# A change to a kernel

A Trainium2 kernel in raw Bass. Each change is traced through the code before it is run; then its result is given, and at the end why.

## The inputs

From the reference program:

~~~python
D_MODEL = 1024
BATCH = 1
SEQ = 256
DEPTH = 2
N_HEADS = 16
QK_NOPE_DIM = 64
QK_ROPE_DIM = 32
QK_DIM = QK_NOPE_DIM + QK_ROPE_DIM
V_HEAD_DIM = 64
Q_LORA_RANK = 384
KV_LORA_RANK = 256
ROPE_THETA = 10000.0
Q_BLOCK = 128
HYENA_WIDTH = 1024
HYENA_ORDER = 2
SHORT_CONV_WIDTH = 3
FILTER_EMB_DIM = 33
FILTER_HIDDEN = 64
DECAY_TARGET = 1e-2
FAST_DECAY_PCT = 0.3
SLOW_DECAY_PCT = 1.5
N_EXPERTS = 16
EC_CAPACITY_FACTOR = 2
EXPERT_FF = 1408
N_BRANCHES = 2
RMS_EPS = 1e-6
COL_Q = 0
COL_KV = COL_Q + Q_LORA_RANK
COL_KROPE = COL_KV + KV_LORA_RANK
COL_HYENA = COL_KROPE + QK_ROPE_DIM
COL_GATE = COL_HYENA + (HYENA_ORDER + 1) * HYENA_WIDTH
IN_COLS = COL_GATE + N_BRANCHES * D_MODEL
kernel_name = "hybrid_mla_hyena_ec_moe_encoder"
~~~

The reference program's inputs, by name, type and shape:

~~~text
x: float32 [1, 256, 1024]
norm1_w: float32 [2, 1024]
w_in: float32 [2, 1024, 5792]
q_a_norm_w: float32 [2, 384]
w_q_b: float32 [2, 384, 1536]
kv_a_norm_w: float32 [2, 256]
w_kv_b: float32 [2, 256, 2048]
q_norm_w: float32 [2, 96]
k_norm_w: float32 [2, 96]
short_conv_w: float32 [2, 3, 3072]
short_conv_b: float32 [2, 3072]
filt_w1: float32 [2, 33, 64]
filt_b1: float32 [2, 64]
filt_freq1: float32 [2, 64]
filt_w2: float32 [2, 64, 64]
filt_b2: float32 [2, 64]
filt_freq2: float32 [2, 64]
filt_w3: float32 [2, 64, 2048]
filt_skip: float32 [2, 2, 1024]
w_attn_branch: float32 [2, 1024, 1024]
w_hyena_branch: float32 [2, 1024, 1024]
w_out: float32 [2, 1024, 1024]
norm2_w: float32 [2, 1024]
router_w: float32 [2, 1024, 16]
expert_w_gate: float32 [2, 16, 1024, 1408]
expert_w_up: float32 [2, 16, 1024, 1408]
expert_w_down: float32 [2, 16, 1408, 1024]
~~~

## The kernel

This version passes the check below. Parts that the changes do not touch are left out, as marked.

~~~python
from contextlib import ExitStack
import concourse.bass as bass
from concourse import mybir
F32 = mybir.dt.float32
ALU = mybir.AluOpType
ACT = mybir.ActivationFunctionType
AX = mybir.AxisListType
ds = bass.ds
P = 128
D, S, DEPTH = 1024, 256, 2
SB, DB = S // P, D // P
NH, NOPE, ROPE, VD = 16, 64, 32, 64
# ... lines 13 to 91 left out
EP = 32
W_N = DB + DB * EP
def build(nc, x, vecs, fvecs, qkw_in, consts_in, decay_in, w_lat, w_q_b, units_in,
          filt12, filt3, filt3_next, w_ga, w_gbu, w_down, w_down_last, out):
    with ExitStack() as ctx:
# ... lines 97 to 114 left out
        ps_t = ctx.enter_context(nc.psum_tensor("ps", [P, 8, 512], F32))
        def bank(b, n=512, off=0, rows=P, row0=0):
            return ps_t[row0:row0 + rows, b, off:off + n]
# ... lines 118 to 154 left out
        mT = uT_t[:, 2048:4096].rearrange("p (i s) -> p i s", s=S)
# ... lines 156 to 223 left out
        tok_sum_dve w_sum_pool wout_psum xmid_dve n2_dve norm2_rms xn2_act xn2T_psum xn2T_dve xn2T_act lgT_psum lgT_dve lg_psum lmax_dve lexp_act
# ... lines 225 to 235 left out
        def _(sp):
            for L in range(DEPTH):
# ... lines 238 to 336 left out
                sp.wait_ge(s["lgT_psum"], (L + 1) * SB)
# ... lines 338 to 425 left out
        def _(pe):
            mm = nc.tensor.matmul
# ... lines 428 to 432 left out
            def unread(count):
                for _ in range(count):
                    mm(bank(7, S), late[:, 0:P], late[:, 0:S], start=True, stop=True)
            def filter_hidden(L, k):
                if k == 0:
                    pe.wait_ge(s["dft_in"], 16)
                    pe.wait_ge(s["filt_in"], 16 * (L + 1))
                    mm(bank(7, S), w12[L][0:33, 0:P], cst[0:33, C_FEAT:C_FEAT + S],
                       start=True, stop=True).then_inc(s["filt_psum"], 1)
                else:
                    pe.wait_ge(s["consts_in"], 16)
                    pe.wait_ge(s["sin_act"], 2 * L + 1)
                    mm(bank(7, S), w12[L][:, 64:64 + P], h1T[L], start=True, stop=True).then_inc(s["filt_psum"], 1)
            def filter_time(L, it):
# ... lines 447 to 452 left out
                for t in range(SB):
# ... lines 454 to 459 left out
                    m = mm(bank(t), h, w, start=True, stop=True)
# ... lines 461 to 464 left out
            def filter_spectrum(L, it, f, bank0):
# ... lines 466 to 468 left out
                for par in range(2):
                    m = mm(bank(bank0 + par, rows=NK), basis(par, f), hflt[L][it % 2][:, par], start=True, stop=True)
                m.then_inc(s["dft_psum"], 1)
            def filter_sum(L, it, b, off):
# ... lines 473 to 475 left out
                for j in range(4):
                    m = mm(bank(b, 1, off + j), habs[L][:, j * P:(j + 1) * P], ones, start=True, stop=True)
# ... lines 478 to 502 left out
            for L in range(DEPTH):
# ... lines 504 to 517 left out
                for t in range(SB):
                    for i in range(DB):
# ... lines 520 to 523 left out
                        mm(bank(4 + 2 * t, QR + ROPE), xw[:, i, t * P:(t + 1) * P], m1[:, i, 0:QR + ROPE],
                           start=i == 0, stop=i == DB - 1)
                    for i in range(DB):
                        m = mm(bank(5 + 2 * t, KVR), xw[:, i, t * P:(t + 1) * P], m1[:, i, QR + ROPE:LAT],
                               start=i == 0, stop=i == DB - 1)
                    if t == 0:
                        pe.wait_ge(s["r_dve"], L + 1)
                        for tt_ in range(SB):
                            m = mm(bank(2, P, tt_ * P), n1[:, tt_:tt_ + 1].to_broadcast([P, P]), ident, start=True, stop=True)
# ... lines 533 to 547 left out
                def half_block(b, k):
                    n, j = 1 + b // 4, b % 4
                    for i in range(4 * k, 4 * k + 4):
                        m = mm(bank(b % 2, S), unit8(L, n)[:, i, j * P:(j + 1) * P], xnT[:, i],
# ... lines 552 to 567 left out
                for g in range(6):
# ... lines 569 to 571 left out
                    for i in range(QB):
                        m = mm(bank((3 + g) % 7), latT[:, i, t * P:(t + 1) * P], m2[L][:, i, c * 512:(c + 1) * 512],
# ... lines 574 to 579 left out
                for g in range(8):
# ... lines 581 to 585 left out
                    for i in range(KVB):
                        m = mm(bank((3 + g % 6) % 7), latT[:, QB + i, t * P:(t + 1) * P], wkv[:, i, c * 512:(c + 1) * 512],
# ... lines 588 to 599 left out
                def gate_product(i, g, dst):
                    for k in range(DB):
                        m = mm(dst, unit8(L, 7 + 2 * (i // 4) + g)[:, k, i % 4 * P:(i % 4 + 1) * P], xnT[:, k],
# ... lines 603 to 611 left out
                def scores(G):
# ... lines 613 to 615 left out
                    for t in range(SB):
                        for hd in range(HEADS):
                            k = slice(NOPE * (hd % 2), NOPE * (hd % 2 + 1))
                            mm(bank(3 + hd, S, t * S), qkT[k, hd // 2, t * P:(t + 1) * P], qkT[k, hd // 2, S:2 * S],
                               start=t == 0, stop=False)
                    for t in range(SB):
                        for hd in range(HEADS):
                            k = slice(ROPE * hd, ROPE * (hd + 1))
                            m = mm(bank(3 + hd, S, t * S), qkT[k, 2, t * P:(t + 1) * P], qkT[k, 2, S:2 * S],
# ... lines 625 to 632 left out
                def values(G, pair):
# ... lines 634 to 637 left out
                    for kb in range(SB):
                        for hd in range(2):
                            m = mm(bank(7, S, rows=VD, row0=VD * hd), v_t[:, kb, (2 * g + hd) * VD:(2 * g + hd + 1) * VD],
# ... lines 641 to 686 left out
                def to_spectrum(it):
# ... lines 688 to 694 left out
                    for f in range(2):
                        for par in range(2):
                            m = mm(bank(2 * f + par, rows=NK), basis(par, f), z_t[:, c, par], start=True, stop=True)
                        m.then_inc(s["zf_psum"], 1)
                def from_spectrum(it):
# ... lines 700 to 702 left out
                    for j in range(4):
                        for par in range(2):
                            for f in range(2):
                                a = C_IF + (2 * par + f) * P
                                m = mm(bank(5 + j // 2, P, (j % 2) * S + par * P), yf[:, 2 * par + f, j * P:(j + 1) * P],
# ... lines 708 to 710 left out
                def branch(i, g):
                    c, j = i // 4, i % 4
                    n = 11 + 2 * c + g
                    if j == 0:
                        unit_arrived(L, n)
                    if i < 2 and g == 0:
                        pe.wait_ge(s["b_dve"], (L + 1) * 8)
                    elif i < 2:
                        pe.wait_ge(s["post_dve"], (L + 1) * 4 + FREE)
                    elif g == 0:
                        pe.wait_ge(s["merged_dve"], L * 8 + i - 1)
                    for k in range(DB):
                        m = mm(bank(2 * (i % 2) + 1, S, g * S), unit8(L, n)[:, k, j * P:(j + 1) * P],
                               (uT if g else aT)[:, k], start=k == 0, stop=k == DB - 1)
                    if g == 1:
                        m.then_inc(s["branch_psum"], 1)
                def own_filter(it):
                    if it < 3:
                        filter_time(0, it + 1)
                    for f in range(2):
                        filter_spectrum(0, it, f, 3 + 2 * f)
                    if it == 0:
                        pe.wait_ge(s["sig_act"], 1)
                    filter_sum(0, it, 2, 0)
                if L == 0:
                    filter_time(0, 0)
                    next_gates()
                    for it in range(3):
                        own_filter(it)
                    z_transposed(0)
                    for f in range(2):
                        filter_spectrum(0, 3, f, 3 + 2 * f)
                    z_transposed(1)
                    filter_sum(0, 3, 2, 0)
                else:
                    z_transposed(0)
                    next_gates()
                    z_transposed(1)
                next_gates()
                to_spectrum(0)
                next_gates()
                next_gates()
                to_spectrum(1)
                next_gates()
                from_spectrum(0)
                next_gates()
                z_transposed(2)
                next_gates()
                to_spectrum(2)
                next_gates()
                from_spectrum(1)
                next_gates()
                z_transposed(3)
                next_gates()
                to_spectrum(3)
                next_gates()
                from_spectrum(2)
                next_gates()
                branch(0, 0)
                next_gates()
                next_gates()
                from_spectrum(3)
                branch(1, 0)
                branch(0, 1)
                branch(1, 1)
                for i in range(2, DB):
                    branch(i, 0)
                    branch(i, 1)
                def product(b, rows, cols, k0=0, k1=4):
                    for k in range(k0, k1):
                        m = mm(bank(b), rows[:, k], cols[:, k * HW:(k + 1) * HW],
                               start=k == 0, stop=k == 3)
                    if k1 == 4:
                        m.then_inc(s["wout_psum"], 1)
                def rows_of(a, half, t):
                    return a[:, 4 * half:4 * half + 4, t * P:(t + 1) * P]
                def w_rows(n, half):
                    return unit(L, n)[:, 4 * HW * half:4 * HW * (half + 1)]
                def w_sum_ready(k):
                    pe.wait_ge(s["w_sum_pool"], L * 4 + k)
                def tok_sum_ready(k):
                    pe.wait_ge(s["tok_sum_dve"], L * 4 + k)
                def added(k):
                    pe.wait_ge(s["xmid_dve"], L * 14 + k)
                def x_transposed(t, c):
                    added(((11, 5), (12, 14))[t][c])
                    for b in (2 * c, 2 * c + 1):
# ... lines 798 to 813 stand in the diff
                       start=True, stop=True).then_inc(s["lg_psum"], 1)
                unit_arrived(L, 16)
                unit_arrived(L, 15)
                pe.wait_ge(s["sig_act"], (L + 1) * 8)
                pe.wait_ge(s["merged_dve"], L * 8 + 4)
                product(7, rows_of(mT, 0, 0), w_rows(16, 0))
                pe.wait_ge(s["merged_dve"], (L + 1) * 8)
                product(5, rows_of(mT, 1, 0), w_rows(16, 1))
                tok_sum_ready(1)
                w_sum_ready(1)
                product(6, rows_of(aT, 0, 0), wsum[0])
                tok_sum_ready(2)
                w_sum_ready(2)
                product(4, rows_of(aT, 1, 0), wsum[1])
                tok_sum_ready(3)
                added(4)
                product(7, rows_of(aT, 1, 1), w_rows(15, 1))
                pe.wait_ge(s["consts_in"], 16)
                x_transposed(0, 1)
                tok_sum_ready(4)
                w_sum_ready(3)
                added(5)
                product(5, rows_of(aT, 0, 1), w_rows(15, 0))
                x_transposed(0, 0)
# ... lines 838 to 851 stand in the diff
                    return mm(bank(4 + k), ident, x3[:, t, c * HW:(c + 1) * HW], start=True, stop=False)
                held(0)
                pe.wait_ge(s["aff_dve"], (L + 1) * SB)
                for t in range(SB):
                    m = tp(bank(0, P, t * P, rows=E), aff[:, t], ident)
                m.then_inc(s["affT_psum"], 1)
                pe.wait_ge(s["consts_in"], 16)
                for k in range(1, 4):
                    m = held(k)
                m.then_inc(s["x_held_psum"], 1)
                pe.wait_ge(s["left_dve"], L + 1)
                for t in range(SB):
                    m = tp(bank(1, E, t * E), work[:, t * P:(t + 1) * P], ident[0:E, 0:E])
                m.then_inc(s["leftT_psum"], 1)
                pe.wait_ge(s["dft_in"], 16)
                pe.wait_ge(s["picked_dve"], L + 1)
                tri = cst[:, C_TRI:C_TRI + P]
                mm(bank(0, SB * E, S), tri, picked, start=True, stop=False)
                mm(bank(0, E, S + E), ones.to_broadcast([P, P]), picked[:, 0:E], start=False,
                   stop=True).then_inc(s["rank_psum"], 1)
                def group(g, last):
                    pe.wait_ge(s["pick_dve"], L * NG + g + 1)
                    pe.wait_ge(s["xn2_act"], (L + 1) * SB)
                    pe.wait_ge(s["o_act"], L * E + g * GROUP + FREE)
                    pe.wait_ge(s["o_dve"], L * E + g * GROUP + FREE)
                    def picked_rows(b):
                        if b >= 2:
                            pe.wait_ge(s["xs_dve"], 4 * (L * NG + g) + b - 1 + FREE)
                        for i in (2 * b, 2 * b + 1):
                            for t in range(SB):
                                m = mm(bank(b % 2, P, (i % 2) * P), xn2[:, t, i * P:(i + 1) * P], pick[:, t],
                                       start=t == 0, stop=t == SB - 1)
                        m.then_inc(s["xs_psum"], 1)
                    picked_rows(0)
                    picked_rows(1)
                    if g:
                        picked_rows(2)
                        picked_rows(3)
                    for q in range(GROUP):
                        e = g * GROUP + q
                        n = L * E + e
                        def product(b, w, i):
                            for j in range(CT):
                                row, c0 = w[i], j * FT
                                if b == 3 and e == 1 and i >= DB - 2 and (i == DB - 1 or j >= 2):
                                    row, c0 = xt, (i - 1) * FF - HELD_AT + j * FT
                                elif b == 3 and e == 1 and i == DB - 3 and j < 3 and L == DEPTH - 1:
                                    row, c0 = cst, C_F + j * FT
                                m = mm(bank(b, QW[j], rows=CAP, row0=CAP * j), xs[:, i, q * CAP:(q + 1) * CAP],
                                       row[:, c0:c0 + QW[j]], start=i == 0, stop=i == DB - 1)
                            return m
                        home = int(second_home(L, e))
                        if home == 0:
                            pe.wait_ge(wga_in[0], L * 8 * E + 8 * e + 32)
                        elif L < DEPTH - 1 and e >= E - 2:
                            pe.wait_ge(wga_in[1], 8 * E + 16 * (e - E) + 96)
                        else:
                            pe.wait_ge(wga_in[1], L * (8 * E + 80) + 8 * (e - 1) + 80)
                        ahead = FILTER_STEPS[q]
                        if q == 2:
                            pe.wait_ge(s["wga_third_in"], 48 * (L + 1))
                        if L == DEPTH - 1 and last and q == GROUP - 1:
                            pe.wait_ge(s["wga_last_in"], 16)
                        pe.wait_ge(s["sil_act"], n + FREE)
                        for i in range(DB):
                            if e == 0 and i == 4:
                                picked_rows(2)
                                picked_rows(3)
                            if q == 0 and i % 2 == 0:
                                pe.wait_ge(s["xs_dve"], 4 * (L * NG + g) + i // 2 + 1 + FREE)
                            m = product(2, wg[home], i)
                            if e == 0 and i in (0, 3, 5):
                                m.then_inc(s["gate_rows"], 1)
                        m.then_inc(s["gate_done"], 1)
                        if last and L < DEPTH - 1 and ahead[0] is not None:
                            filter_ahead(L + 1, ahead[0], n)
                        pe.wait_ge(s["hid_dve"], n + FREE)
                        product(3, wu[home], 0).then_inc(s["gate_a"], 1)
                        pe.wait_ge(s["wgbu_in"], 16 * (L * E + 1 + e))
                        for i in range(1, DB):
# ... lines 932 to 937 left out
                            m = product(3, wu[home], i)
# ... lines 939 to 965 left out
                        for b in range(FB):
                            for c in range(2):
                                for j in range(len(TILES[b])):
                                    m = mm(bank(c, rows=CAP, row0=CAP * j),
# ... lines 970 to 983 left out
                def to_tokens(n, k, t, c):
                    if n - L * E < HELD:
                        mm(bank(4 + k), gselT[:, t * P:(t + 1) * P], o_sb[:, c * 512:(c + 1) * 512],
# ... lines 987 to 989 left out
                    mm(bank(6 + k % 2), gselT[:, t * P:(t + 1) * P], o_sb[:, c * 512:(c + 1) * 512],
                       start=True, stop=True).then_inc(s["y2_psum"], 1)
                def last_output(n):
                    def tiles(c, r0, r1):
                        for r in range(r0, r1):
                            b, j = r // CT, r % CT
                            m = mm(bank(5 - c % 2, QC, rows=CAP, row0=CAP * j), hT[:, b * P + CAP * j:b * P + CAP * (j + 1)],
# ... lines 997 to 999 left out
                    def quarter_to_tokens(c):
                        pe.wait_ge(s["x_dve"], n * 4 + max(c - 1, 0) + X_FREE)
                        for t in range(SB):
                            m = mm(bank(6 + c % 2, QC, t * QC), gselT[:, t * P:(t + 1) * P], o_sb[:, c * QC:(c + 1) * QC],
# ... lines 1004 to 1039 left out
        def _(act):
# ... lines 1041 to 1054 left out
            for L in range(DEPTH):
# ... lines 1056 to 1099 left out
                def odd_filter(M, it, banks):
                    n, c = it // 2, it % 2
                    for f in range(2):
                        act.wait_ge(s["dft_psum"], M * 8 + 2 * it + f + 1)
                        af(spec[M][0:NK, n, 2 + f, c * HW:(c + 1) * HW], bank(banks[f] + 1, rows=NK),
# ... lines 1105 to 1184 left out
                def odd_z(it):
                    if it >= 1:
                        act.wait_ge(s["prod_dve"], L * 4 + it)
                    for f in range(2):
                        act.wait_ge(s["zf_psum"], L * 8 + 2 * it + f + 1)
                        af(ab[:, 2 + f], bank(2 * f + 1, rows=NK), ACT.Copy).then_inc(s["odd_act"], 1)
# ... lines 1191 to 1223 left out
                def scaled_copies(t, b):
                    act.wait_ge(s["xn2T_psum"], L * 8 + 4 * t + (b + 2 * (1 - t)) % 4 + 1)
                    for i in (2 * b, 2 * b + 1):
                        m = af(aT[:, i, t * P:(t + 1) * P], bank(b, P, (i % 2) * S + t * P), ACT.Copy,
                               scale=fvec[:, W_N2 + i:W_N2 + i + 1])
                    m.then_inc(s["xn2T_act"], 1)
# ... lines 1230 to 1238 left out
                scaled_copies(0, 3)
                scaled_copies(0, 1)
# ... lines 1241 to 1243 left out
                scaled_copies(1, 1)
                squares(1, 1)
                root(1)
                scaled_copies(1, 3)
# ... lines 1248 to 1260 left out
                def expert(e, last, ahead=(), held=False):
# ... lines 1262 to 1265 left out
                    af(sil[0:ROWS_LAST, 2 * P:FT], bank(2, P, 2 * P, rows=ROWS_LAST),
# ... lines 1267 to 1304 left out
        def _(dve):
# ... lines 1306 to 1316 left out
            def sine_argument(L, k):
# ... lines 1318 to 1320 left out
                ts(a, bank(7, S, rows=64), vec[0:64, c:c + 1], vec[0:64, c + 1:c + 2], ALU.add, ALU.mult)
# ... lines 1322 to 1343 left out
            def filter_parts(L, it, banks, sums):
                n, c = it // 2, it % 2
                cs = slice(c * HW, (c + 1) * HW)
                for f in range(2):
                    dve.wait_ge(s["hodd_act"], L * 8 + 2 * it + f + 1)
                    even, odd = bank(banks[f], rows=NK), spec[L][0:NK, n, 2 + f, cs]
# ... lines 1350 to 1380 left out
            for L in range(DEPTH):
# ... lines 1382 to 1528 left out
                def sums(it):
                    dve.drain()
                    for f in range(2):
                        dve.wait_ge(s["odd_act"], L * 8 + 2 * it + f + 1)
                        even, odd = bank(2 * f, rows=NK), ab[:, 2 + f]
# ... lines 1534 to 1567 left out
                        for r in range(2):
                            k = n * DB + b0 + r
                            m = stt(uT[:, b0 + r], uT[:, b0 + r], hinv[:, k:k + 1], uT[:, 8 * (n + 1) + b0 + r],
                                    ALU.mult, ALU.mult)
                    m.then_inc(s["post_dve"], 1)
                sums(0)
                products(0)
                spectrum(0)
                sums(1)
                gate_z(0)
                products(1)
                spectrum(1)
                sums(2)
                gate_z(1)
                products(2)
                spectrum(2)
                sums(3)
                products(3)
                gate_z(2)
                spectrum(3)
                gate_z(3)
                for i in range(DB):
                    dve.wait_ge(s["sig_act"], L * 8 + i + 1)
                    dve.wait_ge(s["branch_psum"], L * 8 + i + 1)
                    gm = gm_t[:, i % 2]
                    tt(gm, sg[i], bank(2 * (i % 2) + 1), ALU.mult)
                    dve.drain()
                    tt(mT[:, i], gm[:, 0:S], gm[:, S:2 * S], ALU.add).then_inc(s["merged_dve"], 1)
                def rows_of(a, half, t):
                    return a[:, 4 * half:4 * half + 4, t * P:(t + 1) * P]
                def token_sum(out, a, b, op):
                    tt(out, a, b, op).then_inc(s["tok_sum_dve"], 1)
                def x_add(t, c, b, products):
                    dve.wait_ge(s["wout_psum"], L * 7 + products)
                    xc = x3[:, t, c * 512:(c + 1) * 512]
                    tt(xc, xc, bank(b), ALU.add).then_inc(s["xmid_dve"], 1)
                def scaled_copies(t, b):
                    dve.wait_ge(s["xn2T_psum"], L * 8 + 4 * t + (b + 2 * (1 - t)) % 4 + 1)
                    for i in (2 * b, 2 * b + 1):
                        m = ts(aT[:, i, t * P:(t + 1) * P], bank(b, P, (i % 2) * S + t * P),
                               fvec[:, W_N2 + i:W_N2 + i + 1], None, ALU.mult)
                    m.then_inc(s["xn2T_dve"], 1)
                def logits_by_k(t):
                    dve.wait_ge(s["lgT_psum"], L * SB + t + 1)
                    copy(lgT[:, t * P:(t + 1) * P], bank(4, P, t * P)).then_inc(s["lgT_dve"], 1)
                def inverse_norm(t):
                    dve.wait_ge(s["norm2_rms"], L * SB + t + 1)
                    recip(n2[:, t:t + 1], n2[:, 2 + t:3 + t]).then_inc(s["n2_dve"], 1)
                def largest(t):
                    dve.wait_ge(s["lg_psum"], L * SB + t + 1)
                    reduce(lmax[:, t:t + 1], bank(5 + t, E, t * E), AX.X, ALU.max, negate=True)
                    dve.drain()
                    tt(lmax[:, t:t + 1], lmax[:, t:t + 1], n2[:, t:t + 1], ALU.mult).then_inc(s["lmax_dve"], 1)
                def affinities(t):
                    dve.wait_ge(s["lexp_act"], L * SB + t + 1)
                    recip(lmax[:, 2 + t:3 + t], lmax[:, 2 + t:3 + t])
                    dve.drain()
                    ts(aff[:, t], aff[:, t], lmax[:, 2 + t:3 + t], None, ALU.mult).then_inc(s["aff_dve"], 1)
                dve.drain()
                token_sum(rows_of(aT, 0, 0), rows_of(mT, 0, 1), rows_of(mT, 1, 1), ALU.add)
                dve.drain()
                token_sum(rows_of(aT, 1, 0), rows_of(aT, 0, 0), rows_of(mT, 0, 0), ALU.subtract)
                for t, c in ((0, 1), (0, 0), (1, 0), (1, 1)):
                    x_add(t, c, 7, 1)
                dve.drain()
                token_sum(rows_of(aT, 1, 1), rows_of(mT, 1, 0), rows_of(aT, 1, 0), ALU.subtract)
                token_sum(rows_of(aT, 0, 1), rows_of(mT, 0, 0), rows_of(mT, 0, 1), ALU.subtract)
                dve.drain()
                x_add(0, 1, 5, 2)
                x_add(0, 0, 6, 3)
                x_add(1, 0, 6, 3)
                dve.drain()
                for t, c in ((0, 0), (1, 0), (1, 1)):
                    x_add(t, c, 4, 4)
                dve.drain()
                x_add(0, 0, 7, 5)
                dve.wait_ge(s["fvec_in"], 16 * (L + 1))
                scaled_copies(0, 2)
                dve.drain()
                x_add(1, 0, 5, 6)
# ... lines 1648 to 1659 stand in the diff
                affinities(0)
                affinities(1)
                dve.wait_ge(s["affT_psum"], L + 1)
                left = bank(0, S, rows=E)
                for _ in range(CAP // 8):
                    nc.vector.max(top8, left)
                    dve.drain()
                    m = nc.vector.match_replace(work, top8, left, -1.0)
                    dve.drain()
                    left = work
                m.then_inc(s["left_dve"], 1)
                dve.wait_ge(s["leftT_psum"], L + 1)
                ts(picked, bank(1, SB * E), 0.0, None, ALU.is_lt).then_inc(s["picked_dve"], 1)
                dve.wait_ge(s["rank_psum"], L + 1)
                dve.drain()
                tt(pos_flat, picked, bank(0, SB * E, S), ALU.mult)
                dve.drain()
                def group(g, last, first=False):
                    for t in range(SB):
                        m = tt(pick[:, t].rearrange("p (q c) -> p q c", q=GROUP),
                               cst[:, C_IOTA:C_IOTA + P].rearrange("p (q c) -> p q c", q=GROUP),
                               pos[:, t, ds(g * GROUP, GROUP)].unsqueeze(2).to_broadcast([P, GROUP, CAP]),
                               ALU.is_equal)
                    m.then_inc(s["pick_dve"], 1)
                    for b in range(4):
                        dve.wait_ge(s["xs_psum"], 4 * (L * NG + g) + b + 1)
                        tt(xs[:, 2 * b:2 * b + 2], bank(b % 2, S).rearrange("p (i c) -> p i c", i=2),
                               fvec[:, W_N2 + 2 * b:W_N2 + 2 * b + 2].unsqueeze(2).to_broadcast([P, 2, P]),
                               ALU.mult).then_inc(s["xs_dve"], 1)
                    for q in range(GROUP):
                        e = g * GROUP + q
                        n = L * E + e
                        for t in range(SB):
                            m = ts(gsel[:, t], cst[:, C_IOTA:C_IOTA + P], pos[:, t, ds(e, 1)],
                                   aff[:, t, ds(e, 1)], ALU.is_equal, ALU.mult)
                        m.then_inc(s["gsel_dve"], 1)
                        if last and L < DEPTH - 1 and FILTER_STEPS[q][0] is not None:
                            filter_ahead(L + 1, FILTER_STEPS[q][0])
                        dve.wait_ge(s["sil_act"], n + 1 + FREE)
                        dve.wait_ge(s["up_done"], n + 1 + FREE)
                        tt(hid_e[:, 0:2 * P], sil[:, 0:2 * P], bank(3, 2 * P), ALU.mult)
                        tt(hid_e[0:ROWS_LAST, 2 * P:FT], sil[0:ROWS_LAST, 2 * P:FT],
                           bank(3, P, 2 * P, rows=ROWS_LAST), ALU.mult).then_inc(s["hid_dve"], 1)
                        dve.wait_ge(s["hT_psum"], n + 1)
                        held = first and q < HELD
                        copy(hT[:, 0:2 * P + ROWS_LAST], bank(1 if held else 5, 2 * P + ROWS_LAST)).then_inc(s["hT_dve"], 1)
                        if last and L < DEPTH - 1:
                            filter_ahead(L + 1, FILTER_STEPS[q][1])
                        if last and q == GROUP - 1:
                            last_output(n)
                            return
                        dve.wait_ge(s["o_psum"], n + 1 + FREE)
                        copy(o_sb[:, 512:1024], bank(1)).then_inc(s["o_dve"], 1)
                        for k in range(4):
                            t, c = k // 2, k % 2
                            if held and q < HELD - 1:
                                continue
                            dve.wait_ge(s["y2_psum"], n * 4 + k + 1)
                            xc = x3[:, t, c * 512:(c + 1) * 512]
                            if held:
                                copy(xc, bank(4 + k)).then_inc(s["x_dve"], HELD)
                            else:
                                tt(xc, xc, bank(6 + k % 2), ALU.add).then_inc(s["x_dve"], 1)
                def last_output(n):
                    def added(c):
                        dve.wait_ge(s["y2_psum"], n * 4 + c + 1)
                        xc = x3[:, :, c * QC:(c + 1) * QC]
                        tt(xc, xc, bank(6 + c % 2).rearrange("p (t c) -> p t c", t=SB), ALU.add).then_inc(s["x_dve"], 1)
                    dve.wait_ge(s["o_quarter_psum"], L * 3 + 2)
                    copy(o_sb[:, QC:2 * QC], bank(4, QC)).then_inc(s["o_second_dve"], 1)
                    added(0)
                    dve.wait_ge(s["o_quarter_psum"], L * 3 + 3)
                    copy(o_sb[:, 2 * QC:3 * QC], bank(5, QC)).then_inc(s["o_dve"], 1)
                    for c in range(1, 4):
                        added(c)
                group(0, False, True)
                with dve.Fori(1, NG - 1) as g:
                    group(g, False)
                group(NG - 1, True)
def constants():
# ... lines 1740 to 1768 left out
    c[:, C_SUM:C_SUM + E] = np.arange(P)[:, None] % EP == np.arange(E)[None]
# ... lines 1770 to 1775 left out
def kernel(**inputs):
# ... lines 1777 to 1793 left out
    router = np.pad(k_major(a["router_w"]), ((0, 0), (0, 0), (0, 0), (0, EP - E)))
# ... lines 1795 to 1804 left out
    def half(w, c0):
        return w[..., c0:c0 + HW].reshape(DEPTH, P, UNIT)
    w_a, w_h, w_o = k_major(a["w_attn_branch"]), k_major(a["w_hyena_branch"]), k_major(a["w_out"])
    for c in range(2):
        units += [half(w_in, hy0 + p * D + c * HW) for p in range(3)]
    for c in range(2):
        units += [half(w_in, gate0 + c * HW), half(w_in, gate0 + D + c * HW)]
    for c in range(2):
        units += [half(w_a, c * HW), half(w_h, c * HW)]
    units += [half(w_o, 0), half(w_o, HW)]
# ... lines 1815 to 1839 left out
~~~

## The check

Each version is built for the chip and then run in the instruction-level simulator with its race detector on. The run must end, and the outputs must be finite and agree with the reference within bounds. A version can fail by a data race, a semaphore race, a deadlock, NaN or inf, wrong values, a read of memory that it has not written, or a refusal by the build. The simulator fills memory that was never written with NaN and refuses most reads of bytes that still belong to an earlier tile.

## Change 1, to the kernel above

~~~diff
--- before.py
+++ after.py
@@ -798,16 +798,16 @@
                         for i in (2 * b, 2 * b + 1):
                             m = tp(bank(b, P, i % 2 * S + t * P), x3[:, t, i * P:(i + 1) * P], ident)
                         m.then_inc(s["xn2T_psum"], 1)
-                def logits_by_k(t):
-                    for n in range(DB):
-                        i = (n + 4 * (1 - t)) % DB
-                        if n % 4 == 0:
-                            pe.wait_ge(s["xn2T_dve"], 4 * L + 2 * t + 1 + n // 4)
-                            pe.wait_ge(s["xn2T_act"], 4 * L + 2 * t + 1 + n // 4)
-                        m = mm(bank(4, P, t * P, rows=EP, row0=EP * (i % 4)),
+                def logits_half(t, half):
+                    pe.wait_ge(s["xn2T_dve"], 4 * L + 2 * t + 1 + half)
+                    pe.wait_ge(s["xn2T_act"], 4 * L + 2 * t + 1 + half)
+                    for n in range(4):
+                        i = n + 4 * (half if t else 1 - half)
+                        m = mm(bank(4, P, t * P, rows=EP, row0=EP * n),
                                fvec[:, W_RT + i * EP:W_RT + (i + 1) * EP], aT[:, i, t * P:(t + 1) * P],
-                               start=n < 4, stop=n >= 4)
-                    m.then_inc(s["lgT_psum"], 1)
+                               start=half == 0, stop=half == 1)
+                    if half:
+                        m.then_inc(s["lgT_psum"], 1)
                 def logits(t):
                     pe.wait_ge(s["lgT_dve"], 2 * L + t + 1)
                     mm(bank(5 + t, E, t * E), lgT[:, t * P:(t + 1) * P], cst[:, C_SUM:C_SUM + E],
@@ -838,14 +838,15 @@
                 w_sum_ready(4)
                 added(7)
                 product(6, rows_of(mT, 1, 1), w_rows(16, 1), 0, 2)
+                x_transposed(1, 0)
+                product(6, rows_of(mT, 1, 1), w_rows(16, 1), 2, 4)
                 pe.wait_ge(s["fvec_in"], 16 * (L + 1))
-                logits_by_k(0)
-                x_transposed(1, 0)
-                product(6, rows_of(mT, 1, 1), w_rows(16, 1), 2, 3)
+                logits_half(0, 0)
+                logits_half(0, 1)
+                x_transposed(1, 1)
+                logits_half(1, 0)
                 logits(0)
-                product(6, rows_of(mT, 1, 1), w_rows(16, 1), 3, 4)
-                x_transposed(1, 1)
-                logits_by_k(1)
+                logits_half(1, 1)
                 logits(1)
                 def held(k):
                     t, c = k // 2, k % 2
@@ -1648,12 +1649,12 @@
                 scaled_copies(0, 0)
                 x_add(1, 1, 5, 6)
                 inverse_norm(0)
+                scaled_copies(1, 0)
+                dve.drain()
+                x_add(1, 1, 6, 7)
                 logits_by_k(0)
-                scaled_copies(1, 0)
+                scaled_copies(1, 2)
                 largest(0)
-                dve.drain()
-                x_add(1, 1, 6, 7)
-                scaled_copies(1, 2)
                 inverse_norm(1)
                 logits_by_k(1)
                 largest(1)
~~~

### Trace

1. The diff, hunk by hunk.
   - PE helper: `logits_by_k(t)` becomes `logits_half(t, half)`. It touches bank 4, four 32-row output groups, columns `t*P`, and the semaphores `xn2T_dve`, `xn2T_act` and `lgT_psum`.
   - PE order: `x_transposed(1, 0)` (banks 0 and 1) moves ahead of the t=0 logits. Product 6 finishes as `2, 4`. `x_transposed(1, 1)` (banks 2 and 3) and `logits_half(1, 0)` (bank 4) come before `logits(0)` (bank 5).
   - DVE order: `scaled_copies(1, 0)` and `x_add(1, 1, 6, 7)` move ahead of `logits_by_k(0)`, and `scaled_copies(1, 2)` now follows it.

2. Helper arithmetic. For t=0 the old `i = (n + 4) % 8` gave 4..7, then 0..3. The new `i = n + 4 * (half if t else 1 - half)` gives 4..7 at half 0 and 0..3 at half 1. For t=1 both give 0..3, then 4..7. The row group was `i % 4`, which equals n. `start=half == 0` and `stop=half == 1` match the old `n < 4` and `n >= 4`. The waits are 4L+1, 4L+2 for t=0 and 4L+3, 4L+4 for t=1, as before. `lgT_psum` rises once per t. The helper computes the same sums.

3. Does `logits(0)` between `logits_half(1, 0)` and `logits_half(1, 1)` damage the open group? It writes bank 5 with `start=True`. The Trainium skill's PSUM page limits the clearing of written bits to the output's own 2 KiB bank, so bank 4 keeps its bits. The t=1 start clears bank 4's bits but not its data, and the t=0 group has already ended. Accumulation is sound.

4. `xmid_dve` counts on DVE, per layer:
   - 1 to 4: bank 7 adds.
   - 5: `x_add(0, 1, 5, 2)`. 6 and 7: bank 6.
   - 8 to 10: bank 4. 11: `x_add(0, 0, 7, 5)`.
   - Then `scaled_copies(0, 2)` and a drain, and 12: `x_add(1, 0, 5, 6)`.
   - Then `scaled_copies(0, 0)`, and 13: `x_add(1, 1, 5, 6)`. 14: `x_add(1, 1, 6, 7)`.

   `x_transposed(1, 0)` waits for 12, `x_transposed(1, 1)` for 14. The x3 additions for (t=1, c=0) are 3, 7, 9, 12 and those for (1, 1) are 4, 10, 13, 14, so the data are final at both waits.

5. Deadlock? PE completes product 6 (seventh `wout_psum`) before it waits for 14. Before 14, DVE needs `scaled_copies(1, 0)`, whose wait is 8L+4+0+1 = 8L+5. The (0,1) and (0,0) transposes give 4 increments and `x_transposed(1, 0)` gives 5 and 6, before that wait. `inverse_norm(0)` needs ACT's root for t=0, whose lines are partly left out. `logits_by_k(0)` needs `lgT_psum`, given before `x_transposed(1, 1)`. `scaled_copies(1, 2)` waits for 8L+7, given by `x_transposed(1, 1)`. No cycle shows in the printed lines.

6. Overwrite of aT? `scaled_copies(1, 0)` writes `aT[:, 0:2, 128:256]`, which `product(5, rows_of(aT, 0, 1), ...)` reads. Its wait for transposes issued after that product on PE closes this, since the PE page states that matmuls complete in program order.

7. What held `x_transposed(1, 0)` off banks 0 and 1 before? The old order put `logits_by_k(0)` first, with `xn2T_dve` and `xn2T_act` waited to 4L+2. The DVE count reaches 4L+2 only when `scaled_copies(0, 0)` has finished, the reader of bank 0 at t=0. The visible ACT sequence `scaled_copies(0, 3)`, `scaled_copies(0, 1)` gives the same for bank 1.
   In the new order PE has passed only `added(7)` and `added(12)` at this point.

8. Does `added(12)` cover that reader? The DVE sequence is `x_add(1, 0, 5, 6)` (count 12), then `scaled_copies(0, 0)`. The latter executes
   `ts(aT[:, i, t * P:(t + 1) * P], bank(b, P, (i % 2) * S + t * P), ...)`
   with b=0, reading bank 0, columns 0..127 and 256..383, on 128 partitions. The same increment to 12 releases PE into
   `tp(bank(b, P, i % 2 * S + t * P), x3[:, t, ...], ident)`
   with t=1, b=0: bank 0, columns 128..255 and 384..511, on 128 partitions. Columns are disjoint, but bank and quadrants are the same. The reader's own wait, `xn2T_psum` at 8L+3, was met by `x_transposed(0, 0)`, so it does not follow the new transposes either. PE write and DVE read are unordered. On bank 1, ACT's `scaled_copies(0, 1)` against the b=1 transposes has no printed wait on PE's side either.

9. Is a shared bank with disjoint columns enough? The skill's PSUM page says that a TensorE write and a VectorE read on one bank and quadrant at once raise a collision even at disjoint columns, and that guarding must go by bank and quadrant. Both streams here come after the same semaphore increment and nothing else orders them, so overlap is not excluded.

10. Bank 4 next. DVE's `logits_by_k(0)` reads `bank(4, P, 0)`. The old PE order ran `logits(0)`, with `pe.wait_ge(s["lgT_dve"], 2 * L + t + 1)`, before any t=1 write to bank 4. Now `logits_half(1, 0)` writes bank 4, columns 128..255, all four quadrants, ahead of that wait. Its waits are `xn2T_dve` >= 4L+3, met by `scaled_copies(1, 0)`, which DVE now runs before the bank 4 copy, and `xn2T_act` >= 4L+3, met by ACT's `scaled_copies(1, 1)`. `added(14)` in `x_transposed(1, 1)` is also met before the copy. If ACT were waiting there on anything derived from `logits(0)`, the run would deadlock, because PE issues that later. So this read and write of bank 4 are unordered as well.

11. Remaining banks. `x_transposed(1, 1)` on banks 2 and 3 follows `logits_half(0, 0)`, whose waits cover `scaled_copies(0, 2)` and ACT's (0, 3). `logits(0)` on bank 5 follows `lgT_dve`, after `x_add(1, 1, 5, 6)`. `logits(1)` on bank 6 follows the second `lgT_dve`, after `x_add(1, 1, 6, 7)`. `held(0)` on bank 4 follows `logits(1)`. These are ordered.

12. Weighing: the arithmetic, counts and progress hold. Two places lose their cross-engine order on a PSUM bank: banks 0 and 1 at `x_transposed(1, 0)`, met first in layer 0, and bank 4 at `logits_half(1, 0)`. Bytes do not overlap, so a checker that looked only at bytes would be silent; one that guards banks reports it. The forecast is a PSUM bank conflict, counted as a data race.

Verdict before the run: it fails with a data race (chance of passing: 10 in 100).

### Result

The version failed with a data race.

~~~text
PsumBankConflict: PSUM bank conflict (core 0): PE WRITE(ps) and the earlier DVE READ(ps) both use PSUM bank 0, partitions 0-31, and nothing orders them: the earlier instruction is DVE instruction #362 and engine PE is only synchronized with DVE instructions through #360.
Prior Instruction I-8164 : DVE TensorScalarPtr out=[dt.float32@region_set+16128:[[27136, 128], [1, 128]]] in=[dt.float32@ps_set+256:[[4096, 128], [1, 128]], dt.float32@fvec_set+1:[[264, 128], [1, 1]]] op0=AluOpType.mult reverse0=False op1=AluOpType.bypass reverse1=False apply_transpose=False is_tensor_scalar_addr=False is_scalar_tensor_tensor=False is_tensor_tensor_scan=False negate_second_output=False  update:S[xn2T_dve]++1
Current Instruction I-1611 :  PE Matmult wait:S[xmid_dve]>=12 out=[dt.float32@ps_set+128:[[4096, 128], [1, 128]]] in=[dt.float32@consts_set:[[1618, 128], [1, 128]], dt.float32@x_set+1024:[[2048, 128], [1, 128]]] start_tensor_calc=True stop_tensor_calc=True is_transpose=True tile_size=(128, 128) tile_position=(0, 0) 
~~~

## Trying a fix

Steps 7 and 8 found this: I-8164, DVE #362, is `scaled_copies(0, 0)` reading bank 0, while Matmult I-1611 holds only `xmid_dve` >= 12, covering DVE through #360. Bank 1 needs the matching ACT wait, and step 10's bank 4 write needs `lgT_dve` >= 2L+1.

~~~diff
--- before.py
+++ after.py
@@ -839,4 +839,6 @@
                 added(7)
                 product(6, rows_of(mT, 1, 1), w_rows(16, 1), 0, 2)
+                pe.wait_ge(s["xn2T_dve"], 4 * L + 2)
+                pe.wait_ge(s["xn2T_act"], 4 * L + 2)
                 x_transposed(1, 0)
                 product(6, rows_of(mT, 1, 1), w_rows(16, 1), 2, 4)
@@ -845,4 +847,5 @@
                 logits_half(0, 1)
                 x_transposed(1, 1)
+                pe.wait_ge(s["lgT_dve"], 2 * L + 1)
                 logits_half(1, 0)
                 logits(0)
~~~

The first two waits put the t=0 readers of banks 0 and 1 before the new transposes; the third puts the bank 4 copy before its t=1 writes. DVE reaches these counts with increments PE has already given. The risk is a cycle through left-out ACT lines, but the old order also waited for 4L+2 at this transpose, and ACT work for `scaled_copies(1, 1)` likely needs nothing from `logits(0)`. No count or address changes, so passing is likely. Chance of passing: 88 in 100.

The patched version passed the check.

The run confirms that the three waits end the reported conflict and close no cycle, in the simulator only, since the patched version was not run on a chip. It proves none of the waits alone. The patch cures the fault. It gives up the overlap of t=0 copies with `x_transposed(1, 0)`, and `product(6, ..., 2, 4)` also stands behind the first two waits, though it could precede them. The third wait likewise keeps `logits_half(1, 0)` from overlapping the DVE copy out of bank 4, as the bank rule demands. That ACT's `scaled_copies(1, 1)` needs nothing from `logits(0)` was a guess at left-out lines. The passing run bears it out, because `logits_half(1, 0)` waits for that ACT count before PE issues `logits(0)`.

## Why change 1 failed

The deciding rule, engines kept apart by bank and quadrant, is in the Trainium skill's PSUM page. In the passing kernel `logits_by_k(0)` stood before `x_transposed(1, 0)` and held its two waits, and `logits(0)` held the `lgT_dve` wait before any t=1 write to bank 4. That page measured error status and wrong reads for such overlaps on trn2, so a run on trn2 in which the two overlap would be expected to end with that error and wrong copies (not run).

The trace in hindsight. Step 8 decided it: it named the exact reader, writer and semaphore value, and step 9 gave the bank rule.

One false step: step 7, "PE has passed only `added(7)` and `added(12)`". PE had also passed `added(4)`, `added(5)` twice and `added(11)`; 12 stays the largest, so the finding stands.

The bank 0 pair is settled. Bank 1, ACT's `scaled_copies(0, 1)`, and the bank 4 pair of step 10 were not reported by a run. The patched version orders both, with the `xn2T_act` wait and with the `lgT_dve` wait before `logits_half(1, 0)`, but no run tested either alone. Steps 5, 7 and 10 rest partly on left-out ACT lines.

To carry over. When PE work that reuses a PSUM bank is moved ahead of another PE block, list the semaphore waits inside that block and check which of them protected the bank's earlier VectorE or ScalarE accesses, reads and writes alike, by bank and quadrant even where columns are disjoint.
